# Transformer layers with latent, grouped, differential and stick-breaking attention

A Trainium2 kernel in Tile, and a series of changes to it. Each change is traced through the code, then its result is given.

Activations and weights are split into high and low `F32R` parts, and TensorE sums their products in four PSUM tiles of 1024 columns under tag `ps`. Softmax attention runs through `pipeline`, which scores and exponentiates items a fixed number of steps ahead of the item that it turns. `Item` and `DiffItem` take a row maximum on VectorE, apply `Exp` on ScalarE, transpose on TensorE, and copy the result to SBUF. A `Pair` or `DiffHead` collects the items of one unit, and its `finish` scales the product with the values and hands it on. Tile derives waits from tile accesses and grants the slots of each tag in first-write order: twelve for `U`, seven for `M`, two for `sd`, four for `ps`.

## The inputs

The reference program's inputs, by name, type and shape:

~~~text
x: float32 [1, 512, 1024]
c: float32 [1, 1024]
ctx: float32 [1, 256, 1024]
c_ctx: float32 [1024]
w_ada: float32 [2, 1024, 6144]
b_ada: float32 [2, 6144]
w_in: float32 [2, 1024, 4896]
b_gate: float32 [2, 3072]
mla_q_g: float32 [2, 256]
mla_kv_g: float32 [2, 256]
w_uq: float32 [2, 256, 768]
w_uk: float32 [2, 256, 512]
w_uv: float32 [2, 256, 512]
gqa_q_g: float32 [2, 64]
gqa_k_g: float32 [2, 64]
w_fo: float32 [2, 512, 1024]
w_mo: float32 [2, 512, 1024]
w_go: float32 [2, 512, 1024]
w_o: float32 [2, 1024, 1024]
ln1_g: float32 [2, 1024]
ln1_b: float32 [2, 1024]
w1: float32 [2, 1024, 4096]
w2: float32 [2, 4096, 1024]
ln2_g: float32 [2, 1024]
ln2_b: float32 [2, 1024]
mem_2: float32 [1, 256, 1024]
positions_2: int32 [1, 512]
a_norm_2: float32 [1, 1024]
a_w_in_2: float32 [1, 1024, 3584]
a_q_norm_2: float32 [1, 64]
a_k_norm_2: float32 [1, 64]
a_lambda_q1_2: float32 [1, 64]
a_lambda_k1_2: float32 [1, 64]
a_lambda_q2_2: float32 [1, 64]
a_lambda_k2_2: float32 [1, 64]
a_subln_2: float32 [1, 128]
a_w_out_2: float32 [1, 1024, 1024]
kv_norm_2: float32 [1024]
w_kv_shared_2: float32 [1024, 1536]
b_norm_2: float32 [1, 1024]
b_w_in_2: float32 [1, 1024, 2048]
b_w_out_2: float32 [1, 1024, 1024]
mem_norm_2: float32 [2, 1024]
mem_w_kv_2: float32 [2, 1024, 512]
mem_q_norm_2: float32 [2, 64]
mem_k_norm_2: float32 [2, 64]
~~~

## The kernel

This version passes the check below. Parts that the changes do not touch are left out, as marked.

~~~python
import math
from contextlib import ExitStack
import numpy as np
import concourse.bass as bass
import concourse.tile as tile
from concourse import mybir
F32 = mybir.dt.float32
F32R = mybir.dt.float32r
I32 = mybir.dt.int32
AF = mybir.ActivationFunctionType
ALU = mybir.AluOpType
AX = mybir.AxisListType
P = 128
S = 512
C = 256
T = S + C
D = 1024
EPS = 1e-6
ALPHA = math.sqrt(2.0)
WU = 1040
UW = 3072
NEG = -1.0e30
class Builder:
    def __init__(self, nc, tc, ctx, aps, wspecs):
        self.nc, self.tc, self.aps, self.wspecs = nc, tc, aps, wspecs
        self.n = 0
        self.woff, self.placed, self.ready = 0, {}, {}
        self.cst = ctx.enter_context(tc.tile_pool(name="cst", bufs=1))
        self.wp = ctx.enter_context(tc.tile_pool(name="wp", bufs=3))
        self.big = ctx.enter_context(tc.tile_pool(name="big", bufs=12))
        self.mid = ctx.enter_context(tc.tile_pool(name="mid", bufs=7))
        self.sm = ctx.enter_context(tc.tile_pool(name="sm", bufs=6))
        self.psx = ctx.enter_context(ExitStack())
        self.open_ps()
        self.dr = ctx.enter_context(tc.tile_pool(name="dr", bufs=1, space=bass.MemoryType.DRAM))
        self.flip = 0
    def open_ps(self, n=4):
        self.psx.close()
        self.psn = 4096 // n
        self.psp = self.psx.enter_context(self.tc.tile_pool(name=self.nm("ps"), bufs=n, space=bass.MemoryType.PSUM))
    def nm(self, s):
        self.n += 1
        return f"{s}{self.n}"
    def U(self, shape, dt=F32, name="u"):
        return self.view(self.big.tile([P, UW], dt, tag="U", name=self.nm(name)), shape)
# ... lines 46 to 54 left out
    def M(self, shape, dt=F32, name="m"):
        return self.view(self.mid.tile([P, T], dt, tag="M", name=self.nm(name)), shape)
    def bvec(self, src, spread=True):
        n = src.shape[-1]
        t = self.sm.tile([P, 128], F32, tag="bv", bufs=2, name=self.nm("bv"))
        self.nc.sync.dma_start(t[:, :n], src.partition_broadcast(P) if spread else src)
        return t[:, :n]
    def sml(self, n, name="s"):
        return self.sm.tile([P, n], F32, tag=f"s{n}", name=self.nm(name))
    def ps(self):
        return self.psp.tile([P, 1024], F32, tag="ps", bufs=4, name=self.nm("ps"))
    def stream(self, name, l, r0, nch, c0, nc_):
# ... lines 67 to 73 left out
        raw = self.wp.tile([P, WU], F32, tag="raw", name=self.nm("raw"))
        self.nc.sync.dma_start(raw[:, :n], self.aps["wts"][o:o + P * n].rearrange("(p n) -> p n", p=P))
        return raw[:, :n]
    def weights(self, name, l, r0, nch, c0, nc_, gain=None):
# ... lines 78 to 83 left out
        hi = self.wp.tile([P, 1024], F32R, tag="whi", bufs=2, name=self.nm("whi"))
        lo = self.wp.tile([P, 1024], F32R, tag="wlo", bufs=2, name=self.nm("wlo"))
# ... lines 86 to 102 left out
    def ahead(self, *a):
        self.ready[a[:6]] = self.weights(*a)
    def mm(self, out, a, b, start, stop, **kw):
        self.nc.tensor.matmul(out, a, b, start=start, stop=stop, **kw)
# ... lines 107 to 117 left out
    def evac_copy(self, out, in_):
        self.flip2 = getattr(self, "flip2", 0) + 1
        if self.flip2 % 2:
            self.nc.scalar.copy(out, in_)
        else:
            self.nc.vector.tensor_copy(out, in_)
    def hilo(self, hi, lo, src, scale=None):
        nc = self.nc
        if scale is None:
            nc.scalar.copy(hi, src)
            nc.vector.tensor_tensor(lo, src, hi.bitcast(F32), ALU.subtract)
        else:
            nc.scalar.activation(hi, src, AF.Copy, scale=scale)
            nc.vector.scalar_tensor_tensor(lo, src, scale, hi.bitcast(F32), ALU.mult, ALU.subtract)
# ... lines 132 to 136 left out
    def bn_half(self, t, half):
        if half == 0:
            self.bst[t] = self.sm.tile([P, 2, 6], F32, tag="bst", name=self.nm("bst"))
        self.nc.vector.bn_stats(self.bst[t][:, half, :], self.xs[t][:, half * 512:half * 512 + 512])
    def sum_of(self, t, i):
        if i != 1:
            self.st[t] = self.sm.tile([P, 8], F32, tag="st", bufs=12, name=self.nm("st"))
        return self.st[t][:, i % 2:i % 2 + 1]
    def ln_stats(self, t, parts=2):
# ... lines 146 to 158 left out
        junk = self.mid.tile([P, D], mybir.dt.bfloat16, tag="M", name=self.nm("junk"))
# ... lines 160 to 174 left out
    def groups(streams):
        return [[0, 1, 2, 3], [4, 5]] if 1 in streams else [[0, 1], [2, 3]]
    def modulated(self, groups, l, m, early=False):
        nc = self.nc
        w = P * sum(len(g) for g in groups)
# ... lines 180 to 215 left out
    def fm(self, p, w, k, act, streams, start, stop, segs=None):
        if segs is None:
            segs = [(0, S)] * (0 in streams) + [(S, T)] * (1 in streams)
        for i, (x, y) in enumerate(((0, 0), (0, 1), (1, 0))):
            for a, b in segs:
                self.mm(p[:, a:b], w[x][:, k[0], k[1]], act[y][:, a:b], start and i == 0, stop and i == 2)
    def load_state(self, nt):
        us = [self.U([P, 3, D], F32, "xs") for _ in range(2)]
        self.xs = [us[t // 3][:, t % 3, :] for t in range(nt)]
        for t in range(nt):
            self.nc.sync.dma_start(self.xs[t], self.xsrc[t])
    def save_state(self, nt):
        self.xsrc = [self.xd[t] for t in range(nt)]
        for t in range(nt):
            self.nc.scalar.dma_start(self.xd[t], self.xs[t])
    def consts0(self):
        nc, aps, cst = self.nc, self.aps, self.cst
        cc = self.sm.tile([P, 8, 2], F32, tag="cc", bufs=1, name="cc")
        nc.sync.dma_start(cc, aps["cc"])
        self.cT = cst.tile([P, 8, 32], F32, name="cT")
        nc.vector.memset(self.cT, 0.0)
        nc.scalar.activation(self.cT[:, :, 0:2], cc, AF.Silu)
        pick = cst.tile([P, 33], F32, name="pick")
# ... lines 239 to 241 left out
        self.ident = cst.tile([P, P], F32, name="ident")
        nc.sync.dma_start(self.ident, aps["ident"])
        self.mhalf = cst.tile([P, 16], F32, name="mhalf")
# ... lines 245 to 247 left out
        self.gd = self.dr.tile([24, P, T], F32, name="gd")
        self.xd = self.dr.tile([4, P, D], F32, name="xd")
        self.od = self.dr.tile([3, P, 4, T], F32, name="od")
        self.md = self.dr.tile([2, 2, 2, D], F32, name="md")
    def consts(self):
        nc, aps, cst = self.nc, self.aps, self.cst
        self.ropem = cst.tile([P, 2, 4, 16], F32, name="ropem")
        nc.sync.dma_start(self.ropem, aps["ropem"])
        self.ropeg = cst.tile([P, 2, 4, 32], F32, name="ropeg")
        nc.sync.dma_start(self.ropeg, aps["ropeg"])
        self.cols = cst.tile([P, aps["cols"].shape[1]], F32, name="cols")
# ... lines 259 to 261 left out
        t = cst.tile([P, 5, P], F32R, name="smasks")
# ... lines 263 to 266 left out
        cdh, cdl = (cst.tile([P, 256], F32R, name=n) for n in ("cdh", "cdl"))
        self.hilo(cdh, cdl, raw)
        self.dft_cd = (cdh, cdl)
    def ada(self, l, steps, quick=False):
        nc = self.nc
        if 0 in steps:
            self.modc[l] = self.cst.tile([P, 2, 6, 8], F32, name=f"modc{l}")
        def total(acc, sums):
            p = self.ps()
            for i in range(4):
# ... lines 277 to 280 left out
        def turn(j, acc):
            m, h = j // 2, j % 2
            q = self.ps()
            nc.tensor.transpose(q[:, 0:P], acc, self.ident)
            mc = self.modc[l][:, :, m, 4 * h:4 * h + 4]
            nc.vector.tensor_scalar(mc, q[:, 0:P].rearrange("p (i r) -> p r i", i=4)[:, 0:2, :], float(m in (1, 4)), None,
                                    ALU.add)
            if m in (2, 5):
                for i in range(4):
                    c = h * 512 + i * P
                    nc.sync.dma_start(self.md[l, m // 3, :, c:c + P], acc[32 * i:32 * i + 2, :])
# ... lines 292 to 382 left out
    def fourier(self, l, f, streams):
# ... lines 384 to 389 left out
        for hi, lo, src in ((hiC, loC, self.aps["dft_c"]), (hiS, loS, self.aps["dft_s"])):
            raw = self.wp.tile([P, WU], F32, tag="raw", name=self.nm("raw"))
# ... lines 392 to 395 left out
        for g in range(4):
# ... lines 397 to 408 left out
            for s in streams:
# ... lines 410 to 419 left out
                pc = self.M([P, T], F32, "pc")
                nc.scalar.activation(pc[:, 0:half + 1], p[:, 0:half + 1], AF.Copy, scale=sc)
                o = out[:, t0 * P:t0 * P + 2 * half]
                nc.vector.scalar_tensor_tensor(o[:, 0:half], p[:, 512:512 + half], -sc, pc[:, 0:half],
                                               ALU.mult, ALU.add)
                nc.vector.scalar_tensor_tensor(o[:, half + 1:][:, ::-1], p[:, 513:512 + half], sc, pc[:, 1:half],
                                               ALU.mult, ALU.add)
                nc.vector.tensor_copy(o[:, half:half + 1], pc[:, half:half + 1])
# ... lines 428 to 435 left out
    def along(gen, other, n):
        for x in gen:
            for _ in range(n):
                next(other, None)
            yield x
        yield from other
    @staticmethod
    def drain(gen):
        for _ in gen:
            pass
    def exp_ln(self):
        self.tc.keep_in_program_order(self.nc.scalar.preload_act_table_set("natural_log_exp_and_others"))
    def pipeline(self, groups, fill=iter(()), before=iter(()), after=iter(()), every=1):
        depth, items, owner, plan, made = 2, [], [], {}, []
        def make(i):
            unit = groups[i][1]()
            made.append(unit)
            for x in unit.items():
                owner.append(i)
                items.append(x)
        for piece in groups[0][0]:
            piece()
            next(before, None)
        make(0)
        for x in items[:depth]:
            x.score()
            next(before, None)
        self.drain(before)
        self.exp_ln()
        for x in items[:depth]:
            x.exps()
        k = 0
        while k <= len(items):
            i = owner[k] if k < len(items) else len(groups)
            if (k == 0 or i != owner[k - 1]) and i + 1 < len(groups):
                pieces = groups[i + 1][0] + [lambda i=i: make(i + 1)]
                room = max(len(items) - depth - k, 0)
                for j, piece in enumerate(pieces):
                    plan.setdefault(k + (j * room) // len(pieces) if j + 1 < len(pieces) else k + room, []).append(piece)
            due = plan.pop(k, [])
            early = due if k + depth >= len(items) else []
            for piece in early:
                piece()
            new = items[k + depth] if k + depth < len(items) else None
            if new:
                new.score()
            if k < len(items):
                items[k].turn()
            if new:
                new.exps()
            for piece in due[len(early):]:
                piece()
            if k % every == 0:
                next(fill, None)
            if i + 1 >= len(groups) and not new:
                next(after, None)
            if k and (k == len(items) or i != owner[k - 1]):
                made[owner[k - 1]].finish()
            k += 1
    def mla(self, l, ckv, cq, kvs, streams):
        nc = self.nc
        w = T if 1 in streams else S
        tiles = list(range(w // P))
        segs = [(0, S, 0, 6)] + [(S, C, 4, 2)] * (1 in streams)
        st = {}
        def vals():
            v = st["v"] = self.U([P, 6, 512], F32, "vm")
            for pr, p in self.tok([2], "w_uv", l, 0, 512, ckv, list(range(6))):
                self.evac_copy(v[:, pr[0]:pr[0] + 2, :], p)
        def group(hp):
            hg = hp // 2
            def qproj():
                q = st["q"] = self.U([P, 6, 4, 96], F32, "q")
                for pr, p in self.tok([2], "w_uq", l, hg * 384, 384, cq, tiles):
                    nc.scalar.activation(q[:, pr[0]:pr[0] + 2].rearrange("p t h d -> p t (h d)"),
                                         p[:, :, 0:384], AF.Copy, scale=96 ** -0.5)
                for t in range(4):
                    self.rope(q[:, t, :, 64:96], self.ropem[:, 0, t, :], self.ropem[:, 1, t, :], 4, 16)
            def keys():
                if hp % 2 == 0:
                    st["wk"] = self.weights("w_uk", l, 0, 2, hg * 256, 256)
                pk = self.ps()
                for c in range(2):
                    self.fm(pk, st["wk"], (c, slice((hp % 2) * P, (hp % 2) * P + P)), ckv[c], (0, 1), c == 0, c == 1)
                if hp < 2:
                    st[hp] = [self.U([P, 4, T], F32R, "kq") for _ in range(2)]
                    for z in st[hp]:
                        nc.vector.tensor_copy(z[64:96, 0:2, :], kvs[0:32, 2:4, :])
                else:
                    st[hp] = st[hp - 2]
                for h in range(2):
                    z = st[hp][h]
                    self.hilo(z[0:64, 0, :], z[0:64, 1, :], pk[64 * h:64 * h + 64, :T])
            def queries(h):
                z = st[hp][h]
                pq = self.heads_T([(t, st["q"][:, t, 2 * (hp % 2) + h, :]) for t in tiles], 96)
                self.hilo(z[0:96, 2, :w], z[0:96, 3, :w], pq[0:96, :w])
            pieces = [qproj] * (hp % 2 == 0) + [keys, lambda: queries(0), lambda: queries(1)]
            def pair():
                z, v = st[hp], st["v"]
                mx = [[(z[h][0:96, 2, :], z[h][0:96, 0, :]), (z[h][0:96, 2, :], z[h][0:96, 1, :]),
                       (z[h][0:96, 3, :], z[h][0:96, 0, :])] for h in range(2)]
                vv = [v[:, :, (2 * hp + h) * 64:(2 * hp + h) * 64 + 64] for h in range(2)]
                def done(o):
                    if hp < 3:
                        nc.sync.dma_start(self.od[1, :, hp, :w], o)
                    else:
                        self.last = o
                return Pair(self, mx, vv, segs, done)
            return pieces, pair
        return [group(hp) for hp in range(4)], vals
    def rope(self, x, cos, sin, nh, n):
        nc = self.nc
        c = cos.unsqueeze(1).to_broadcast([P, nh, n])
        s = sin.unsqueeze(1).to_broadcast([P, nh, n])
        a, b = x[:, :, 0:n], x[:, :, n:2 * n]
        m, k = self.M([P, 2, nh, n], F32, "rp"), self.M([P, 2, nh, n], F32, "rq")
        nc.vector.tensor_tensor(m[:, 0], a, c, ALU.mult)
        nc.vector.tensor_tensor(m[:, 1], b, s, ALU.mult)
        nc.vector.tensor_tensor(k[:, 0], a, s, ALU.mult)
        nc.vector.tensor_tensor(k[:, 1], b, c, ALU.mult)
        nc.vector.tensor_tensor(a, m[:, 0], m[:, 1], ALU.subtract)
        nc.vector.tensor_tensor(b, k[:, 0], k[:, 1], ALU.add)
    def head_rms(self, x, nh, d, scale):
        nc = self.nc
        sq = self.M([P, nh, d], F32, "sq")
        nc.scalar.activation(sq, x, AF.Square)
        ss = self.sml(nh, "ss")
        nc.vector.tensor_reduce(ss, sq, AX.X, ALU.add)
        k = 1.0 / (scale * scale)
        ve = self.sml(nh, "ve")
        nc.vector.tensor_scalar(ve, ss, k / d, k * EPS, ALU.mult, ALU.add)
        r = self.sml(nh, "rs")
        nc.gpsimd.tensor_tensor(r, ve, self.mhalf[:, :nh], ALU.pow)
        return r.unsqueeze(2).to_broadcast([P, nh, d])
    def head_norm(self, x, nh, d, scale):
        self.nc.vector.tensor_tensor(x, x, self.head_rms(x, nh, d, scale), ALU.mult)
# ... lines 573 to 577 left out
    def shift(self, out, in_):
        self.nc.scalar.dma_start(out.bitcast(F32), in_.bitcast(F32))
# ... lines 580 to 594 left out
    def stacked(q, k):
        return [(q, k[0]), (q, k[1])]
    def gqa(self, l, qg, kg, vg, streams):
# ... lines 598 to 600 left out
        st = {}
        def group(hp):
            def keys():
                uk = self.U([P, 2, 2, T], F32R, "gk")
                st["k"] = [(uk[:, h, 0, :], uk[:, h, 1, :]) for h in range(2)]
                self.stack_k([(t, kg[:, t, :]) for t in range(6)], st["k"], T)
            def queries():
                uq = self.U([P, 2, T], F32R, "qs")
                st[hp] = [uq[:, h, :] for h in range(2)]
                self.stack_q([(t, qg[:, t, hp * P:hp * P + P]) for t in tiles], st[hp], w, [hp // 2 * 64] * 2)
            def pair():
                kv = hp // 2
                mx = [self.stacked(st[hp][h], st["k"][kv]) for h in range(2)]
                done = lambda o: self.nc.sync.dma_start(self.od[2, :, hp, :w], o)
                return Pair(self, mx, [vg[:, :, kv * 64:kv * 64 + 64]] * 2, segs, done)
            return [keys] * (hp == 0) + [queries], pair
        return [group(hp) for hp in range(4)]
    def kv_q(self, l, hT, streams, rest, hook):
# ... lines 619 to 670 left out
        return r, gq, [lambda: latent("ckv", ckr, ssk, 6, "mla_kv_g"), lambda: latent("cq", cqr, ssq, nq, "mla_q_g")]
    def norm_T(self, raw, ss, nt, gain):
        nc = self.nc
        ve = self.sml(6, "ve")
# ... lines 675 to 684 left out
    def project(self, l, streams):
# ... lines 686 to 697 left out
        def room():
            act.append((self.U([P, 4, w], F32R, "ohi"), self.U([P, 4, w], F32R, "olo")))
        def product(jp, i):
            wt = self.weights(branches[i][1], l, 0, 4, jp * 256, 256)
            ps = [self.ps() for _ in range(2)]
# ... lines 703 to 741 left out
        self.mixed = [(mh[j // 4][:, j % 4, :], ml[j // 4][:, j % 4, :]) for j in range(8)]
    def residual(self, p, pr, half, gate, first, last):
        nc = self.nc
        for j, t in enumerate(pr):
# ... lines 746 to 754 left out
    def w_o(self, l, mix, streams):
# ... lines 756 to 760 left out
        return hT, self.into_x("w_o", l, 0, mix, groups, gate, g, b, parts, True)
    def into_x(self, name, l, base, acts, groups, gate, g, b, parts, first=False):
        for i, grp in enumerate(groups):
            for half in range(2):
# ... lines 765 to 775 left out
        return parts[1]
    def mlp(self, l, streams, hT, rest, fill, parts):
        nc = self.nc
        w = T if 1 in streams else S
# ... lines 780 to 783 left out
        for fb in range(8):
            ahi, alo = self.U([P, 4, w], F32R, "ahi"), self.U([P, 4, w], F32R, "alo")
            unit = lambda fp, h: self.weights("w1", l, h * 512, 4, fb * 512 + fp * 256, 256)
            def product(pab, h, wt, g=None):
                for k, p in enumerate(pab):
                    for c in range(4):
# ... lines 790 to 899 left out
    def first(self):
# ... lines 901 to 904 left out
        return self.layer(1, *self.layer(0, hT, (), hook))
    def rms_T(self, xs, groups, gain, own=False):
        nc = self.nc
        w = P * sum(len(g) for g in groups)
# ... lines 909 to 934 left out
    def mem_kv(self, l):
        nc = self.nc
        r = {}
        def norm():
            u = self.U([P, 2, D], F32, "mem")
            nc.sync.dma_start(u, self.aps["mem_2"].rearrange("o (t p) d -> p (o t) d", p=P))
            r["h"], (r["part"],) = self.rms_T([u[:, t, :] for t in range(2)], [[0, 1]], self.col("mem_norm_2", l), True)
            next(r["part"])
        def product():
            (_, p), = self.tok([2, 2, 2, 2], "mem_w_kv_2", l, 0, 512, r["h"], [0, 1])
            km, vm = self.M([P, 2, 256], F32, "km"), self.U([P, 2, 256], F32, "vm")
# ... lines 946 to 952 left out
            r["km"] = km
        def stack():
            ks = r["k"] = self.U([P, 8, 256], F32R, "ks")
            for hp in range(2):
                self.stack_k([(t, r["km"][:, t, hp * P:hp * P + P]) for t in range(2)],
                             [(ks[:, 4 * hp + 2 * h, :], ks[:, 4 * hp + 2 * h + 1, :]) for h in range(2)], C)
        return lambda: (r["k"], r["v"]), [norm, lambda: self.drain(r["part"]), product, stack]
    def mem_q(self, l, qm):
        nc = self.nc
        g = self.bvec(self.aps["mem_q_norm_2"][l]).unsqueeze(1).to_broadcast([P, 4, 64])
        qs = [qm[:, t, :].rearrange("p (h d) -> p h d", h=4) for t in range(4)]
        rs = [self.head_rms(q, 4, 64, 0.125) for q in qs]
        for q, r in zip(qs, rs):
            nc.vector.tensor_tensor(q, q, r, ALU.mult)
            nc.vector.tensor_tensor(q, q, g, ALU.mult)
    def mem_groups(self, qm, ks, vm, done):
        def group(hp):
            q = []
            def queries():
                u = self.U([P, 2, S], F32R, "mqs")
                q.extend(u[:, h, :] for h in range(2))
                self.stack_q([(t, qm[:, t, hp * P:hp * P + P]) for t in range(4)], q, S)
            def pair():
                k = [(ks[:, 4 * hp + 2 * h, :], ks[:, 4 * hp + 2 * h + 1, :]) for h in range(2)]
                mx = [self.stacked(q[h], k[h]) for h in range(2)]
                vv = [vm[:, :, (2 * hp + h) * 64:(2 * hp + h) * 64 + 64] for h in range(2)]
                return Pair(self, mx, vv, [(0, S, 0, 2)], lambda o: done(hp, o))
            return [queries], pair
        return [group(hp) for hp in range(2)]
    def rope_tables(self):
        nc, sm = self.nc, self.sm
        n = 32
        def t(dt=F32):
            return sm.tile([P, n], dt, tag="rt", bufs=8, name=self.nm("rt"))
        pos = sm.tile([P, 4], I32, tag="pos", bufs=1, name="pos")
        nc.sync.dma_start(pos, self.aps["pos"])
        pf = sm.tile([P, 4], F32, tag="posf", bufs=1, name="posf")
        nc.vector.tensor_copy(pf, pos)
        inv = sm.tile([P, 8], F32, tag="inv", bufs=1, name="inv")
# ... lines 992 to 1022 left out
        hp = sm.tile([P, 1], F32, tag="hp", bufs=1, name="hp")
        nc.vector.memset(hp, math.pi / 2)
        self.rsin = sm.tile([P, 4, 8], F32, tag="rsin", bufs=1, name="rsin")
        self.rcos = sm.tile([P, 4, 8], F32, tag="rcos", bufs=1, name="rcos")
        nc.scalar.activation(self.rsin.rearrange("p t f -> p (t f)"), r, AF.Sin)
        nc.scalar.activation(self.rcos.rearrange("p t f -> p (t f)"), a, AF.Sin, bias=hp, scale=-1.0)
    def lam_(self):
        nc = self.nc
        e = []
        for i in (1, 2):
            a, b = (self.bvec(self.aps[f"a_lambda_{x}{i}_2"][0]) for x in "qk")
            m = self.sm.tile([P, 64], F32, tag="lm", bufs=2, name=self.nm("lm"))
# ... lines 1035 to 1039 left out
        lam = self.sm.tile([P, 1], F32, tag="lam", bufs=1, name="lam")
# ... lines 1041 to 1044 left out
    def tok_to(self, name, l, c0, ncol, hT, out, gain=None, tiles=(0, 1, 2, 3)):
        step = 384 if ncol % 384 == 0 else 256
        units = [2, 2, 2, 2] if step == 384 else [4, 4]
        def piece(o):
            for pr, p in self.tok(units, name, l, c0 + o, step, hT, tiles, 0, gain):
                if callable(out):
                    out(pr, o, p[:, :, 0:step])
                else:
                    self.evac_copy(out[:, pr[0]:pr[0] + 2, o:o + step], p[:, :, 0:step])
        return [lambda o=o: piece(o) for o in range(0, ncol, step)]
    def fm_cols(self, name, l, c0, nblk, hT, evac, gain=None):
        def piece(b):
            pa, pb = self.ps(), self.ps()
            for h in range(2):
                wt = self.weights(name, l, h * 512, 4, c0 + b * P, 256, gain)
                for k, p in enumerate((pa, pb)):
                    for c in range(4):
                        self.fm(p, wt, (c, slice(k * P, k * P + P)), hT[h * 4 + c], (0,), h == 0 and c == 0, h == 1 and c == 3)
            evac(b, pa)
            evac(b + 1, pb)
# ... lines 1065 to 1094 left out
    def gate_cols(self, name, c0, nblk, hT, g0, gain=None):
        def gate(b, p):
            t = self.M([P, T], F32, "gm")
            self.nc.scalar.activation(t[:, :S], p[:, :S], AF.Silu)
            self.nc.scalar.dma_start(self.gd[g0 + b, :, :S], t[:, :S])
        return self.fm_cols(name, 0, c0, nblk, hT, gate, gain)
# ... lines 1101 to 1110 left out
    def block_a(self, hT, rest):
        nc = self.nc
        w = "a_w_in_2"
        q, k = (self.U([P, 4, 768], F32, n) for n in "qk")
        v = self.U([P, 24, P], F32, "v").rearrange("p (t h) d -> p t h d", t=4)
        for grp in self.groups((0,)):
            for piece in self.tok_to(w, 0, 0, 768, hT, q, None, grp):
                piece()
            self.drain(rest)
        self.save_state(4)
        for piece in self.tok_to(w, 0, 768, 768, hT, k):
            piece()
        def post(t):
            zs = [x[:, t, :].rearrange("p (h d) -> p h d", h=12) for x in (q, k)]
            rs = [self.head_rms(z, 12, 64, sc) for z, sc in zip(zs, (0.125, 1.0))]
            for z, r, name in zip(zs, rs, ("a_q_norm_2", "a_k_norm_2")):
                nc.vector.tensor_tensor(z, z, r, ALU.mult)
                g = self.bvec(self.aps[name][0]).unsqueeze(1).to_broadcast([P, 12, 64])
                nc.vector.tensor_tensor(z, z, g, ALU.mult)
                self.rope(z[:, :, 0:16], self.rcos[:, t, :], self.rsin[:, t, :], 12, 8)
        posts = [lambda t=t: post(t) for t in range(4)]
        def silu(pr, o, p):
            t = self.M([P, 2, 384], F32, "sg")
            nc.scalar.activation(t, p, AF.Silu)
            nc.scalar.dma_start(self.gd[2 + pr[0]:4 + pr[0], :, o:o + 384].rearrange("t p n -> p t n"), t)
        def values(pr, o, p):
            for j, t in enumerate(pr):
                self.evac_copy(v[:, t, o // P:o // P + 3, 0:P], p[:, j, :].rearrange("p (h d) -> p h d", d=P))
        mem, mem_pieces = self.mem_kv(0)
        qm = []
        def qmp():
            qm.append(self.U([P, 4, 256], F32, "qm"))
            for piece in self.tok_to(w, 0, 2304, 256, hT, qm[0]):
                piece()
        sil = self.tok_to(w, 0, 2560, 768, hT, silu)
        v0, v1 = self.tok_to(w, 0, 1536, 768, hT, values)
        norm, flip, product, stack = mem_pieces
        for piece in (norm, qmp, flip, v0, product, lambda: self.mem_q(0, qm[0]), posts[0], sil[0], stack, posts[1], posts[2],
                      sil[1], posts[3]):
            piece()
        before = (f() for f in self.gate_cols(w, 3328, 2, hT, 0))
        o = []
        st, y = {}, [None] * 8
        def stacks(hp, c):
            if c == 0:
                us = [self.U([P, 6, S], F32R, "dqk") for _ in range(2)]
                z = [us[i // 6][:, i % 6, :] for i in range(12)]
                st[hp] = [[z[2 * cc:2 * cc + 2] for cc in range(2)],
                          [[z[4 + 4 * cc + 2 * g:6 + 4 * cc + 2 * g] for g in range(2)] for cc in range(2)]]
            sl = slice(c * 384 + hp * P, c * 384 + hp * P + P)
            self.stack_q([(t, q[:, t, sl]) for t in range(4)], st[hp][0][c], S)
            self.stack_k([(t, k[:, t, sl]) for t in range(4)], st[hp][1][c], S)
        def group(hd):
            hp, h = hd // 2, hd % 2
            def head():
                qs, ks = ([st[hp][x][c][h] for c in range(2)] for x in range(2))
                return DiffHead(self, qs, ks, v[:, :, hd, :], self.nlam, out(hd), lambda z: norm(hd, z))
            pieces = [lambda: stacks(hp + h, 1 - h)] * (hd < 5)
            if hd == 5:
                pieces += [lambda: self.mem_y(y, 0)] + [lambda j=j: chunk(j) for j in range(3)]
            return pieces, head
        def out(hd):
            if not hd:
                o.append(self.U([P, 4, 768], F32, "o"))
            return o[0][:, :, hd * P:(hd + 1) * P]
        def norm(hd, z):
            g = self.bvec(self.aps["a_subln_2"][0]).unsqueeze(1).to_broadcast([P, 4, P])
            sg = self.M([P, 4, P], F32, "sg")
            nc.sync.dma_start(sg, self.gd[2:6, :, hd * P:(hd + 1) * P].rearrange("t p n -> p t n"))
            nc.gpsimd.tensor_tensor(sg, sg, g, ALU.mult)
            nc.gpsimd.tensor_tensor(z, z, self.head_rms(z, 4, P, 1.0 - LAMBDA_INIT), ALU.mult)
            nc.gpsimd.tensor_tensor(z, z, sg, ALU.mult)
        def chunk(j):
            p = self.heads_T([(t, o[0][:, t, j * P:(j + 1) * P]) for t in range(4)], P)
            y[j] = self.y_chunk(j)
            self.hilo(*y[j], p[:, :S])
        memory = self.mem_groups(qm[0], *mem(), self.mem_out)
        memory[1][0].append(lambda: stacks(0, 0))
        self.pipeline(memory + [group(hd) for hd in range(6)], (f() for f in [v1]), before)
        for j in range(3, 5):
            chunk(j)
        self.load_state(4)
        xT, parts = self.rms_T(self.xs, self.groups((0,)), None)
        return xT, self.out_proj("a_w_out_2", y, parts, lambda: chunk(5))
    def block_b(self, xT, rest):
        nc = self.nc
        gk, gb = self.col("kv_norm_2"), self.col("b_norm_2")
        v = self.U([P, 4, 768], F32, "v")
        qm = self.U([P, 4, 256], F32, "qm")
        w = "b_w_in_2"
        mem, mem_pieces = self.mem_kv(1)
        vs = lambda grp: self.tok_to("w_kv_shared_2", None, 768, 768, xT, v, gk, grp)
        for piece in vs((0, 1)):
            piece()
        self.drain(rest)
        vs((2, 3))[0]()
        self.save_state(4)
        products = self.tok_to(w, 0, 768, 256, xT, qm, gb) + self.gate_cols(w, 1024, 8, xT, 0, gb)
        norm, flip, product, stack = mem_pieces
        for piece in (norm, products[0], flip, products[1], lambda: self.mem_q(1, qm), product, products[2], products[3], stack):
            piece()
        y = [None] * 8
        sb, preps = self.stick_breaking(xT, gk, gb, v, y, lambda: self.mem_y(y, 6))
        idle = [lambda: None] * 2
        fill = vs((2, 3))[1:] + idle + preps[:1] + idle + preps[1:]
        self.pipeline(self.mem_groups(qm, *mem(), self.mem_out), (f() for f in fill), (f() for f in products[4:]))
        sb()
        self.load_state(4)
        self.out_proj("b_w_out_2", y)
    def stick_breaking(self, xT, gk, gb, v, y, first):
# ... lines 1221 to 1223 left out
        def bank(tag):
            return self.psp.tile([P, S], F32, tag=tag, bufs=6 if tag == "z" else 2, name=self.nm(tag))
# ... lines 1226 to 1244 left out
        def place(b, u):
            t = z[u][(2, 0, 1, 0)[b]]
            o = (0, 128, 0, 0)[b]
            return t[:, o:o + S - b * P]
# ... lines 1249 to 1291 left out
        def make(hp, g):
            y[hp] = self.y_chunk(hp)
            self.hilo(*y[hp], g[:, :S])
        def run():
# ... lines 1296 to 1315 left out
            self.open_ps()
        return run, [lambda i=i: prep(0, i, self.ps()[:, 0:S]) for i in (1, 0)]
    def second(self, hT, rest):
        self.block_b(*self.block_a(hT, rest))
LAMBDA_INIT = 0.8 - 0.6 * math.exp(-0.3 * 0)
def two_pi_parts():
    from fractions import Fraction
    x = 2 * Fraction("3.14159265358979323846264338327950288419716939937510582097494459")
    out = []
    for _ in range(7):
        e = math.floor(math.log2(float(x)))
        c = Fraction(math.floor(x / Fraction(2) ** (e - 11))) * Fraction(2) ** (e - 11)
        out.append(float(c))
        x -= c
    return out
TWO_PI = two_pi_parts()
class Pair:
    def __init__(self, b, mx, v, segs, done):
        self.b, self.mx, self.v, self.segs, self.done = b, mx, v, segs, done
        self.w = sum(s[1] for s in segs)
        self.eT = {}
        self.sums = b.sm.tile([P, 6, 2], F32, tag="se", bufs=3, name=b.nm("se"))
    def items(self):
        out = []
        for i, (q0, nq, c0, nch) in enumerate(self.segs):
            tiles = range(q0 // P, (q0 + nq) // P)
            if nch > 2:
                out += [Item(self, i, [h], t) for h in range(2) for t in tiles]
            else:
                out += [Item(self, i, [0, 1], t) for t in tiles]
        return out
    def turned(self, i, hs):
        b, (_, nq, _, nch) = self.b, self.segs[i]
        key = i, hs[0]
        if key not in self.eT:
            if i:
                e = [b.M([P, nch, nq], F32, "ec").unsqueeze(1) for _ in hs]
            elif len(hs) > 1:
                u = b.U([P, 2, nch, nq], F32, "eT")
                e = [u[:, h:h + 1] for h in hs]
                e.append(u)
            else:
                e = [b.U([P, nch, nq], F32, "eT").unsqueeze(1)]
            for h, x in zip(hs, e):
                self.eT[i, h] = x
            self.eT[i, "all"] = e[2:]
        return self.eT[i, "all"] or [self.eT[i, h] for h in hs]
    def finish(self):
        b, nc, w = self.b, self.b.nc, self.w
        nt = w // P
        r = b.sm.tile([P, 6, 2], F32, tag="re", bufs=2, name=b.nm("re"))
        nc.vector.reciprocal(r[:, :nt, :], self.sums[:, :nt, :])
        u, v = b.M([P, 6, 2, 64], F32, "ru"), b.M([P, T], F32, "ov")[:, :w]
        nc.gpsimd.tensor_copy(u[:, :nt], r[:, :nt, :].unsqueeze(3).to_broadcast([P, nt, 2, 64]))
        p = b.ps()
        for t in range(nt):
            nc.tensor.transpose(p[:, t * P:(t + 1) * P], u[:, t].rearrange("p h n -> p (h n)"), b.ident)
        nc.scalar.copy(v, p[:, :w])
        o = b.ps()
        for i, (q0, nq, c0, nch) in enumerate(self.segs):
            for c in range(nch):
                for h in range(2):
                    b.mm(o[64 * h:64 * h + 64, q0:q0 + nq], self.v[h][:, c0 + c, :], self.eT[i, h][:, 0, c, :],
                         c == 0, c == nch - 1, tile_position=(0, 64 * h))
        nc.vector.tensor_tensor(v, o[:, :w], v, ALU.mult)
        self.done(v)
class Item:
    def __init__(self, pair, i, hs, t):
        self.p, self.i, self.hs, self.t = pair, i, hs, t
        _, _, self.c0, self.nch = pair.segs[i]
    def score(self):
        b, n = self.p.b, self.nch * P
        p = self.ps = b.ps()
        k0 = self.c0 * P
        for j, h in enumerate(self.hs):
            mx = self.p.mx[h]
            for a in range(0, n, 512):
                m = min(512, n - a)
                for x, (q, k) in enumerate(mx):
                    b.mm(p[:, j * n + a:j * n + a + m], q[:, self.t * P:(self.t + 1) * P], k[:, k0 + a:k0 + a + m], x == 0,
                         x == len(mx) - 1)
        nh = len(self.hs)
        self.st = b.sm.tile([P, 2], F32, tag="sx", bufs=5, name=b.nm("sx"))
        b.nc.vector.tensor_reduce(self.st[:, 0:nh], p[:, :nh * n].rearrange("p (h n) -> p h n", h=nh), AX.X, ALU.max,
                                  negate=True)
    def exps(self):
        b, n, nh, s = self.p.b, self.nch * P, len(self.hs), self.st
        nc = b.nc
        self.e = b.M([P, T], F32, "e")
        for j in range(nh):
            h = self.hs[j]
            nc.scalar.activation(self.e[:, j * n:(j + 1) * n], self.ps[:, j * n:(j + 1) * n], AF.Exp, bias=s[:, j:j + 1],
                                 accum_out=self.p.sums[:, self.t, h:h + 1])
    def turn(self):
        b, n = self.p.b, self.nch
        p = b.ps()
        for c in range(len(self.hs) * n):
            b.nc.tensor.transpose(p[:, c * P:(c + 1) * P], self.e[:, c * P:(c + 1) * P], b.ident)
        out = self.p.turned(self.i, self.hs)
        q0 = self.t * P - self.p.segs[self.i][0]
        w = len(self.hs) // len(out) * n
        for j, o in enumerate(out):
            b.evac_copy(o[:, :, :, q0:q0 + P], p[:, j * w * P:(j + 1) * w * P].rearrange("p (h c q) -> p h c q", c=n, q=P))
class DiffHead:
    def __init__(self, b, q, k, v, nlam, out, done):
        self.b, self.v, self.nlam, self.out, self.done = b, v, nlam, out, done
        self.mx = [b.stacked(q[c], k[c]) for c in range(2)]
        self.e = self.pv = None
        self.st = b.sm.tile([P, 4, 2, 4], F32, tag="sd", bufs=2, name=b.nm("sd"))
    def items(self):
        return [DiffItem(self, (0, 1), 0, {1: 0, 0: 512}), DiffItem(self, (2,), 768, {2: 0}), DiffItem(self, (3,), 1536, {3: 0})]
    def finish(self):
        b, nc = self.b, self.b.nc
        r = self.st[:, 2, 0, :].unsqueeze(2).to_broadcast([P, 4, P])
        nc.vector.tensor_tensor(self.out, self.pv.rearrange("p (t d) -> p t d", t=4), r, ALU.mult)
        self.done(self.out)
class DiffItem:
    def __init__(self, head, ts, a, at):
        self.p, self.ts, self.a, self.at = head, ts, a, at
    def score(self):
        b = self.p.b
        p = self.ps = b.ps()
        for t in self.ts:
            n = (t + 1) * P
            for c in range(2):
                o = p[:, self.at[t] + (512 if t == 2 else n) * c:][:, :n]
                for i, (q, k) in enumerate(self.p.mx[c]):
                    b.mm(o, q[:, t * P:(t + 1) * P], k[:, :n], i == 0, False)
                b.mm(o[:, n - P:], b.identr, b.cmask, False, True)
        for t in self.ts:
            n = (t + 1) * P
            x = p[:, self.at[t]:]
            x = x.rearrange("p (c n) -> p c n", c=2)[:, :, :n] if t > 1 else x[:, :2 * n].rearrange("p (c n) -> p c n", c=2)
            b.nc.vector.tensor_reduce(self.p.st[:, 0, :, t], x, AX.X, ALU.max, negate=True)
    def place(self, t, c):
        n = (t + 1) * P
        a = self.a + self.at[t] + n * c
        return self.p.e[:, a:a + n]
    def exps(self):
        h, b = self.p, self.p.b
        nc, st = b.nc, h.st
        if h.e is None:
            h.e = b.U([P, 2560], F32, "e")
        for t in self.ts:
            n = (t + 1) * P
            for c in range(2):
                x = self.ps[:, self.at[t] + (512 if t == 2 else n) * c:][:, :n]
                nc.scalar.activation(self.place(t, c), x, AF.Exp, bias=st[:, 0, c, t:t + 1], accum_out=st[:, 1, c, t:t + 1])
        a, z = self.ts[0], self.ts[-1] + 1
        nc.vector.reciprocal(st[:, 2, :, a:z], st[:, 1, :, a:z])
        nc.vector.scalar_tensor_tensor(st[:, 3, 0, a:z], st[:, 2, 1, a:z], h.nlam, st[:, 1, 0, a:z], ALU.mult, ALU.mult)
        for t in self.ts:
            x, y = self.place(t, 0), self.place(t, 1)
            nc.vector.scalar_tensor_tensor(x, y, st[:, 3, 0, t:t + 1], x, ALU.mult, ALU.add)
    def turn(self):
        h, b = self.p, self.p.b
        p, n = b.ps(), 0
        for t in self.ts:
            for c in range(t + 1):
                b.nc.tensor.transpose(p[:, n * P:(n + 1) * P], self.place(t, 0)[:, c * P:(c + 1) * P], b.ident)
                n += 1
        w = self.w = b.M([P, n, P], F32, "wT")
        b.evac_copy(w, p[:, :n * P].rearrange("p (c q) -> p c q", c=n))
        if h.pv is None:
            h.pv = b.ps()[:, 0:S]
        n = 0
        for t in self.ts:
            for c in range(t + 1):
                b.mm(h.pv[:, t * P:(t + 1) * P], w[:, n, :], h.v[:, c, :], c == 0, c == t)
                n += 1
def shape_tables():
    out = {}
    out["ident"] = np.eye(P, dtype=np.float32)
    tok = np.arange(S)
    rows, cols = (tok // 64).astype(np.float32), (tok % 64).astype(np.float32)
    for name, d in (("ropem", 32), ("ropeg", 64)):
        n = d // 4
        fr = np.power(np.float32(10000.0), (-np.arange(n, dtype=np.float32) / np.float32(n))).astype(np.float32)
        ang = np.concatenate([rows[:, None] * fr, cols[:, None] * fr], -1).astype(np.float64)
        t = np.stack([np.cos(ang), np.sin(ang)]).astype(np.float32)
        out[name] = np.ascontiguousarray(t.reshape(2, 4, P, d // 2).transpose(2, 0, 1, 3))
    k = np.arange(S)
# ... lines 1498 to 1503 left out
    i = np.arange(P)
    sm = np.stack([np.eye(P), np.where(i[:, None] < i[None, :], 0.0, NEG),
                   np.where(i[:, None] >= i[None, :], -1.0, 0.0), -np.ones((P, P)),
                   np.where(i[:, None] >= i[None, :], 0.0, NEG)])
    out["smasks"] = np.ascontiguousarray(sm.astype(np.float32).transpose(1, 0, 2))
    inv = np.power(np.float32(500000.0), -np.arange(0, 16, 2, dtype=np.float32) / np.float32(16)).astype(np.float32)
    out["inv2"] = np.ascontiguousarray(np.broadcast_to(inv, (P, 8)))
    return out
COLS = ("b_gate", "mla_q_g", "mla_kv_g", "a_norm_2", "kv_norm_2", "b_norm_2", "mem_norm_2")
ROWS = ("x", "ctx", "gqa_k_g", "gqa_q_g", "ln1_g", "ln1_b", "ln2_g", "ln2_b", "mem_2", "a_q_norm_2", "a_k_norm_2",
        "a_lambda_q1_2", "a_lambda_k1_2", "a_lambda_q2_2", "a_lambda_k2_2", "a_subln_2", "mem_q_norm_2", "mem_k_norm_2")
MATS = ("w_ada", "w_in", "w_uq", "w_uk", "w_uv", "w_fo", "w_mo", "w_go", "w_o", "w1", "w2", "a_w_in_2", "a_w_out_2",
# ... lines 1516 to 1541 left out
def build(inputs):
# ... lines 1543 to 1546 left out
    aps = {k: nc.dram_tensor(f"in_{k}", a.shape, mybir.dt.from_np(a.dtype), kind="ExternalInput").ap()
           for k, a in arrays.items()}
    size = sum(i[k].size for k in MATS)
    aps["wts"] = nc.dram_tensor("in_wts", (size,), F32, kind="ExternalInput").ap()
    aps["out"] = nc.dram_tensor("out_0_dram", (1, S, D), F32, kind="ExternalOutput").ap()
# ... lines 1552 to 1567 left out
~~~

## The check

Each version is built for the chip and then run in the instruction-level simulator with its race detector on. The run must end, and the outputs must be finite and agree with the reference within bounds. A version can fail by a data race (a PSUM bank conflict among them), a semaphore race, a deadlock, NaN or inf, wrong values, a read of memory that it has not written, or a refusal by the build. The simulator fills memory that was never written with NaN and refuses most reads of bytes that still belong to an earlier tile. Tile gives a tile its slot at its first write; tiles of one tag take their slots in the order in which the code first writes them, while other ready work may be reordered; a deadlock over slots is found when the kernel is built.

## Change 1, to the kernel above

~~~diff
--- before.py
+++ after.py
@@ -445,8 +445,8 @@
             pass
     def exp_ln(self):
         self.tc.keep_in_program_order(self.nc.scalar.preload_act_table_set("natural_log_exp_and_others"))
-    def pipeline(self, groups, fill=iter(()), before=iter(()), after=iter(()), every=1):
-        depth, items, owner, plan, made = 2, [], [], {}, []
+    def pipeline(self, groups, fill=iter(()), before=iter(()), after=iter(()), depth=2):
+        items, owner, plan, made = [], [], {}, []
         def make(i):
             unit = groups[i][1]()
             made.append(unit)
@@ -477,20 +477,22 @@
             for piece in early:
                 piece()
             new = items[k + depth] if k + depth < len(items) else None
+            over = [made[owner[k - 1]]] if k and (k == len(items) or i != owner[k - 1]) else []
+            if over and over[0].soon:
+                over.pop().finish()
             if new:
                 new.score()
             if k < len(items):
                 items[k].turn()
             if new:
                 new.exps()
+            for unit in over:
+                unit.finish()
             for piece in due[len(early):]:
                 piece()
-            if k % every == 0:
-                next(fill, None)
+            next(fill, None)
             if i + 1 >= len(groups) and not new:
                 next(after, None)
-            if k and (k == len(items) or i != owner[k - 1]):
-                made[owner[k - 1]].finish()
             k += 1
     def mla(self, l, ckv, cq, kvs, streams):
         nc = self.nc
@@ -1118,17 +1120,17 @@
                 piece()
             self.drain(rest)
         self.save_state(4)
+        def post(i, t):
+            z = (q, k)[i][:, t, :].rearrange("p (h d) -> p h d", h=12)
+            nc.vector.tensor_tensor(z, z, self.head_rms(z, 12, 64, (0.125, 1.0)[i]), ALU.mult)
+            g = self.bvec(self.aps[("a_q_norm_2", "a_k_norm_2")[i]][0]).unsqueeze(1).to_broadcast([P, 12, 64])
+            nc.vector.tensor_tensor(z, z, g, ALU.mult)
+            self.rope(z[:, :, 0:16], self.rcos[:, t, :], self.rsin[:, t, :], 12, 8)
+        posts = iter([lambda i=i, t=t: post(i, t) for i in range(2) for t in range(4)])
         for piece in self.tok_to(w, 0, 768, 768, hT, k):
             piece()
-        def post(t):
-            zs = [x[:, t, :].rearrange("p (h d) -> p h d", h=12) for x in (q, k)]
-            rs = [self.head_rms(z, 12, 64, sc) for z, sc in zip(zs, (0.125, 1.0))]
-            for z, r, name in zip(zs, rs, ("a_q_norm_2", "a_k_norm_2")):
-                nc.vector.tensor_tensor(z, z, r, ALU.mult)
-                g = self.bvec(self.aps[name][0]).unsqueeze(1).to_broadcast([P, 12, 64])
-                nc.vector.tensor_tensor(z, z, g, ALU.mult)
-                self.rope(z[:, :, 0:16], self.rcos[:, t, :], self.rsin[:, t, :], 12, 8)
-        posts = [lambda t=t: post(t) for t in range(4)]
+            next(posts)()
+            next(posts)()
         def silu(pr, o, p):
             t = self.M([P, 2, 384], F32, "sg")
             nc.scalar.activation(t, p, AF.Silu)
@@ -1145,8 +1147,8 @@
         sil = self.tok_to(w, 0, 2560, 768, hT, silu)
         v0, v1 = self.tok_to(w, 0, 1536, 768, hT, values)
         norm, flip, product, stack = mem_pieces
-        for piece in (norm, qmp, flip, v0, product, lambda: self.mem_q(0, qm[0]), posts[0], sil[0], stack, posts[1], posts[2],
-                      sil[1], posts[3]):
+        for piece in (norm, qmp, next(posts), flip, v0, next(posts), product, lambda: self.mem_q(0, qm[0]), next(posts), sil[0],
+                      stack, next(posts), sil[1]):
             piece()
         before = (f() for f in self.gate_cols(w, 3328, 2, hT, 0))
         o = []
@@ -1186,7 +1188,7 @@
             self.hilo(*y[j], p[:, :S])
         memory = self.mem_groups(qm[0], *mem(), self.mem_out)
         memory[1][0].append(lambda: stacks(0, 0))
-        self.pipeline(memory + [group(hd) for hd in range(6)], (f() for f in [v1]), before)
+        self.pipeline(memory + [group(hd) for hd in range(6)], (f() for f in [v1]), before, depth=3)
         for j in range(3, 5):
             chunk(j)
         self.load_state(4)
@@ -1330,6 +1332,7 @@
     return out
 TWO_PI = two_pi_parts()
 class Pair:
+    soon = False
     def __init__(self, b, mx, v, segs, done):
         self.b, self.mx, self.v, self.segs, self.done = b, mx, v, segs, done
         self.w = sum(s[1] for s in segs)
@@ -1343,6 +1346,7 @@
                 out += [Item(self, i, [h], t) for h in range(2) for t in tiles]
             else:
                 out += [Item(self, i, [0, 1], t) for t in tiles]
+        out[-1].last = True
         return out
     def turned(self, i, hs):
         b, (_, nq, _, nch) = self.b, self.segs[i]
@@ -1360,13 +1364,15 @@
                 self.eT[i, h] = x
             self.eT[i, "all"] = e[2:]
         return self.eT[i, "all"] or [self.eT[i, h] for h in hs]
+    def summed(self):
+        b, nt = self.b, self.w // P
+        r = b.sm.tile([P, 6, 2], F32, tag="re", bufs=2, name=b.nm("re"))
+        b.nc.vector.reciprocal(r[:, :nt, :], self.sums[:, :nt, :])
+        self.u = b.M([P, 6, 2, 64], F32, "ru")
+        b.nc.gpsimd.tensor_copy(self.u[:, :nt], r[:, :nt, :].unsqueeze(3).to_broadcast([P, nt, 2, 64]))
     def finish(self):
         b, nc, w = self.b, self.b.nc, self.w
-        nt = w // P
-        r = b.sm.tile([P, 6, 2], F32, tag="re", bufs=2, name=b.nm("re"))
-        nc.vector.reciprocal(r[:, :nt, :], self.sums[:, :nt, :])
-        u, v = b.M([P, 6, 2, 64], F32, "ru"), b.M([P, T], F32, "ov")[:, :w]
-        nc.gpsimd.tensor_copy(u[:, :nt], r[:, :nt, :].unsqueeze(3).to_broadcast([P, nt, 2, 64]))
+        nt, u, v = w // P, self.u, b.M([P, T], F32, "ov")[:, :w]
         p = b.ps()
         for t in range(nt):
             nc.tensor.transpose(p[:, t * P:(t + 1) * P], u[:, t].rearrange("p h n -> p (h n)"), b.ident)
@@ -1380,6 +1386,7 @@
         nc.vector.tensor_tensor(v, o[:, :w], v, ALU.mult)
         self.done(v)
 class Item:
+    last = False
     def __init__(self, pair, i, hs, t):
         self.p, self.i, self.hs, self.t = pair, i, hs, t
         _, _, self.c0, self.nch = pair.segs[i]
@@ -1416,7 +1423,10 @@
         w = len(self.hs) // len(out) * n
         for j, o in enumerate(out):
             b.evac_copy(o[:, :, :, q0:q0 + P], p[:, j * w * P:(j + 1) * w * P].rearrange("p (h c q) -> p h c q", c=n, q=P))
+        if self.last:
+            self.p.summed()
 class DiffHead:
+    soon = True
     def __init__(self, b, q, k, v, nlam, out, done):
         self.b, self.v, self.nlam, self.out, self.done = b, v, nlam, out, done
         self.mx = [b.stacked(q[c], k[c]) for c in range(2)]
~~~

The change adds a `depth` argument to `pipeline`, sets it to three in `block_a`, moves `finish` earlier, splits `Pair.summed` out of it, and spreads the q and k `post` steps. Two things are to be checked: whether the two `sd` slots suffice for every `DiffHead` in flight at that depth, and whether `ru`, held from the last `Item.turn` until `Pair.finish`, fits the seven `M` slots.

`sd` has `bufs=2`. A head first writes it in the `tensor_reduce` of `score` and last reads it in the `tensor_tensor` of `finish`. A head has three items, so at its first item `room` is 3 - 3 = 0, `make(i + 1)` runs as an early piece, and `new` is the next head's first item. Three heads meet in that step. `soon = True` sends the oldest through `over.pop().finish()` before `new.score()`. Its `pv` was completed by the `(3,)` item's turn one step before, and `o` is first written ahead of the new head's `e`, so nothing it needs is coded later. Its slot comes free, and two suffice.

`ru` is written in the last item's `turn` and read in the next step's `finish`, which precedes the remaining due pieces. In `block_a` the `M` tiles that the printed lines hold then are three `e`, `ru` and `ov`: five of seven. At the default depth a pair with a context segment holds two `e`, two `ec`, `ru` and `ov`, six.

Verdict: it passes the check.

Result: the version passed the check.

## Change 2, on top of change 1

~~~diff
--- before.py
+++ after.py
@@ -477,22 +477,19 @@
             for piece in early:
                 piece()
             new = items[k + depth] if k + depth < len(items) else None
-            over = [made[owner[k - 1]]] if k and (k == len(items) or i != owner[k - 1]) else []
-            if over and over[0].soon:
-                over.pop().finish()
             if new:
                 new.score()
             if k < len(items):
                 items[k].turn()
             if new:
                 new.exps()
-            for unit in over:
-                unit.finish()
             for piece in due[len(early):]:
                 piece()
             next(fill, None)
             if i + 1 >= len(groups) and not new:
                 next(after, None)
+            if k and (k == len(items) or i != owner[k - 1]):
+                made[owner[k - 1]].finish()
             k += 1
     def mla(self, l, ckv, cq, kvs, streams):
         nc = self.nc
@@ -1332,7 +1329,6 @@
     return out
 TWO_PI = two_pi_parts()
 class Pair:
-    soon = False
     def __init__(self, b, mx, v, segs, done):
         self.b, self.mx, self.v, self.segs, self.done = b, mx, v, segs, done
         self.w = sum(s[1] for s in segs)
@@ -1413,6 +1409,8 @@
             h = self.hs[j]
             nc.scalar.activation(self.e[:, j * n:(j + 1) * n], self.ps[:, j * n:(j + 1) * n], AF.Exp, bias=s[:, j:j + 1],
                                  accum_out=self.p.sums[:, self.t, h:h + 1])
+        if self.last:
+            self.p.summed()
     def turn(self):
         b, n = self.p.b, self.nch
         p = b.ps()
@@ -1423,10 +1421,7 @@
         w = len(self.hs) // len(out) * n
         for j, o in enumerate(out):
             b.evac_copy(o[:, :, :, q0:q0 + P], p[:, j * w * P:(j + 1) * w * P].rearrange("p (h c q) -> p h c q", c=n, q=P))
-        if self.last:
-            self.p.summed()
 class DiffHead:
-    soon = True
     def __init__(self, b, q, k, v, nlam, out, done):
         self.b, self.v, self.nlam, self.out, self.done = b, v, nlam, out, done
         self.mx = [b.stacked(q[c], k[c]) for c in range(2)]
@@ -1479,15 +1474,16 @@
             nc.vector.scalar_tensor_tensor(x, y, st[:, 3, 0, t:t + 1], x, ALU.mult, ALU.add)
     def turn(self):
         h, b = self.p, self.p.b
-        p, n = b.ps(), 0
+        if h.pv is None:
+            x = b.ps()
+            h.pv, h.turned = x[:, 0:S], x[:, S:]
+        p, n = h.turned, 0
         for t in self.ts:
             for c in range(t + 1):
                 b.nc.tensor.transpose(p[:, n * P:(n + 1) * P], self.place(t, 0)[:, c * P:(c + 1) * P], b.ident)
                 n += 1
         w = self.w = b.M([P, n, P], F32, "wT")
         b.evac_copy(w, p[:, :n * P].rearrange("p (c q) -> p c q", c=n))
-        if h.pv is None:
-            h.pv = b.ps()[:, 0:S]
         n = 0
         for t in self.ts:
             for c in range(t + 1):
~~~

The change puts every `finish` at the end of its `pipeline` step, calls `summed` from `Item.exps`, and keeps `h.pv` and `h.turned` in one `ps` tile. Two things are to be checked: whether `sd` and `U` slots can be granted in first-write order when `score` and `exps` precede an older head's `finish`, and whether `ru`, now written earlier, fits the `M` slots.

A head has three items and `depth=3` makes `room` 0, so at head 1's first item head 2 is made early. The code order of that step is head 2's `score`, head 1's `turn`, head 2's `exps`, and only then `made[owner[k - 1]].finish()` for head 0. Heads 0 and 1 hold both `sd` slots, so the `tensor_reduce` in head 2's `score` waits until head 0's `finish` has read `self.st[:, 2, 0, :]`. That `finish` makes the first write of `o`, a `U` tile. Head 2's `e` is a `U` tile first written earlier in the code, so `o` must wait behind it even if slots are free. The `Exp` that writes `e` takes its bias from head 2's `sd`. The circle is `sd` to `finish` to `o` to `e` to `sd`.

`ps` then fills: two head tiles and two score tiles of head 2 stay held, and its third score gets none. `ru` is no obstacle: two `ru`, three `e` and one `ov` are six of seven `M` slots. The build cannot finish the schedule.

Verdict: it deadlocks.

Result: the version deadlocked.

~~~text
DeadlockException: Deadlock detected!
Tile whi3686_22655 (needed by I-22657, InstTensorCopy from kernel.py::98) is waiting for a slot of tag 'whi' of pool 'wp' (bufs=2); all of that tag's slots are held by whi3680_22615, whi3683_22635.
Tile raw3696_22723 (needed by I-22724, InstDMACopy from kernel.py::75) is waiting for a slot of tag 'raw' of pool 'wp' (bufs=3); all of that tag's slots are held by raw3685_22653, raw3689_22680, raw3692_22700.
Tile ps3587_22128 (needed by I-22129, InstMatmult from kernel.py::106) is waiting for a slot of tag 'ps' of pool 'ps1' (bufs=4); all of that tag's slots are held by ps3558_21951, ps3575_22058, ps3576_22073, ps3585_22107.
[cut]
~~~

## Change 3, on top of change 1

~~~diff
--- before.py
+++ after.py
@@ -1479,15 +1479,16 @@
             nc.vector.scalar_tensor_tensor(x, y, st[:, 3, 0, t:t + 1], x, ALU.mult, ALU.add)
     def turn(self):
         h, b = self.p, self.p.b
-        p, n = b.ps(), 0
+        if h.pv is None:
+            x = b.ps()
+            h.pv, h.turned = x[:, 0:S], x[:, S:]
+        p, n = h.turned, 0
         for t in self.ts:
             for c in range(t + 1):
                 b.nc.tensor.transpose(p[:, n * P:(n + 1) * P], self.place(t, 0)[:, c * P:(c + 1) * P], b.ident)
                 n += 1
         w = self.w = b.M([P, n, P], F32, "wT")
         b.evac_copy(w, p[:, :n * P].rearrange("p (c q) -> p c q", c=n))
-        if h.pv is None:
-            h.pv = b.ps()[:, 0:S]
         n = 0
         for t in self.ts:
             for c in range(t + 1):
~~~

The change gives each `DiffHead` one `ps` tile, with `h.pv` in its first 512 columns and the transposes of all three items in the rest, `h.turned`. Two things are to be checked: whether each item's transposes fit `h.turned` and wait for the previous `evac_copy`, and whether the transposes leave the sums accumulated in `h.pv` intact until `finish` reads them.

A `ps` tile has 1024 fp32 columns, two 2 KiB banks, so `x[:, 0:S]` is one bank and `x[:, S:]` the other. The items `(0, 1)`, `(2,)` and `(3,)` make 3, 3 and 4 transposes of 128 columns: 384, 384 and 512, and the last fills `h.turned` exactly. The next item's transposes overwrite columns that the previous `evac_copy` reads, an overlap inside one tile that Tile orders with a wait. The products read `w`, an `M` tile, and never `h.turned`.

The Trainium skill's page "PSUM — Partial Sum Buffer" states that a matmul with `first_mm` clears written-bits only in the bank that it writes, and clears no data. The transposes write the other bank. Inside the `h.pv` bank each `t` has its own 128 columns, and its group from `c == 0` to `c == t` is issued whole before the next `t` starts, so a later start clears bits of finished columns and leaves their sums. At the first step of a head after head 0, one old tile, one new tile and one score tile use at most three of four `ps` slots.

Verdict: it passes the check.

Result: the version passed the check.

## Change 4, on top of change 3

~~~diff
--- before.py
+++ after.py
@@ -477,22 +477,19 @@
             for piece in early:
                 piece()
             new = items[k + depth] if k + depth < len(items) else None
-            over = [made[owner[k - 1]]] if k and (k == len(items) or i != owner[k - 1]) else []
-            if over and over[0].soon:
-                over.pop().finish()
             if new:
                 new.score()
             if k < len(items):
                 items[k].turn()
             if new:
                 new.exps()
-            for unit in over:
-                unit.finish()
             for piece in due[len(early):]:
                 piece()
             next(fill, None)
             if i + 1 >= len(groups) and not new:
                 next(after, None)
+            if k and (k == len(items) or i != owner[k - 1]):
+                made[owner[k - 1]].finish()
             k += 1
     def mla(self, l, ckv, cq, kvs, streams):
         nc = self.nc
@@ -1332,7 +1329,6 @@
     return out
 TWO_PI = two_pi_parts()
 class Pair:
-    soon = False
     def __init__(self, b, mx, v, segs, done):
         self.b, self.mx, self.v, self.segs, self.done = b, mx, v, segs, done
         self.w = sum(s[1] for s in segs)
@@ -1413,6 +1409,8 @@
             h = self.hs[j]
             nc.scalar.activation(self.e[:, j * n:(j + 1) * n], self.ps[:, j * n:(j + 1) * n], AF.Exp, bias=s[:, j:j + 1],
                                  accum_out=self.p.sums[:, self.t, h:h + 1])
+        if self.last:
+            self.p.summed()
     def turn(self):
         b, n = self.p.b, self.nch
         p = b.ps()
~~~

The change drops `soon` handling from `pipeline`, calls `finish` at the end of each step for all units, and adds a `summed` call in `Item.exps` beside the one in `Item.turn`. Two things are to be checked: whether `Pair.finish` gets a valid `ru` with `summed` called twice under the `M` and `re` slot limits, and whether `sd` and `U` slots are obtainable when `score` and `exps` precede `DiffHead.finish`.

For a pair's last item, `exps` now calls `summed` after every `Exp` of the pair has added to `sums`, and `turn` calls it again on the same sums. The second call rebinds `self.u`, so `finish` transposes the second `ru`. The first has no reader and is released after its own `tensor_copy`; each `re` tile is read only by the copy that follows it, so two slots serve. With three `e`, one `ov` and both pairs' `ru`, `M` holds six of seven.

At head 1's first item `room` is 0 and head 2 is made early in that step. The step runs head 2's `score`, head 1's `turn`, head 2's `exps`, and last head 0's `finish`. Heads 0 and 1 own the two `sd` slots, so head 2's `tensor_reduce` waits for that `finish`. It must make the first write of `o`, whose turn in tag `U` comes after head 2's `e`. The `Exp` that first writes `e` takes its bias from the `sd` still waiting. `sd`, `finish`, `o` and `e` wait in a ring, and the build deadlocks.

Verdict: it deadlocks.

Result: the version deadlocked.

~~~text
DeadlockException: Deadlock detected!
Tile whi3722_22727 (needed by I-22729, InstTensorCopy from kernel.py::98) is waiting for a slot of tag 'whi' of pool 'wp' (bufs=2); all of that tag's slots are held by whi3716_22687, whi3719_22707.
Tile raw3732_22795 (needed by I-22796, InstDMACopy from kernel.py::75) is waiting for a slot of tag 'raw' of pool 'wp' (bufs=3); all of that tag's slots are held by raw3721_22725, raw3725_22752, raw3728_22772.
Tile ps3623_22200 (needed by I-22201, InstMatmult from kernel.py::106) is waiting for a slot of tag 'ps' of pool 'ps1' (bufs=4); all of that tag's slots are held by ps3594_22023, ps3611_22130, ps3612_22145, ps3621_22179.
[cut]
~~~

## Change 5, on top of change 3

~~~diff
--- before.py
+++ after.py
@@ -477,17 +477,14 @@
             for piece in early:
                 piece()
             new = items[k + depth] if k + depth < len(items) else None
-            over = [made[owner[k - 1]]] if k and (k == len(items) or i != owner[k - 1]) else []
-            if over and over[0].soon:
-                over.pop().finish()
             if new:
                 new.score()
             if k < len(items):
                 items[k].turn()
             if new:
                 new.exps()
-            for unit in over:
-                unit.finish()
+            if k and (k == len(items) or i != owner[k - 1]):
+                made[owner[k - 1]].finish()
             for piece in due[len(early):]:
                 piece()
             next(fill, None)
@@ -1332,7 +1329,6 @@
     return out
 TWO_PI = two_pi_parts()
 class Pair:
-    soon = False
     def __init__(self, b, mx, v, segs, done):
         self.b, self.mx, self.v, self.segs, self.done = b, mx, v, segs, done
         self.w = sum(s[1] for s in segs)
@@ -1426,7 +1422,6 @@
         if self.last:
             self.p.summed()
 class DiffHead:
-    soon = True
     def __init__(self, b, q, k, v, nlam, out, done):
         self.b, self.v, self.nlam, self.out, self.done = b, v, nlam, out, done
         self.mx = [b.stacked(q[c], k[c]) for c in range(2)]
~~~

The change removes `soon` and `over`, so every unit's `finish` runs after `new.exps()` and before the remaining due pieces. Two things are to be checked: whether the first writes of `sd`, the head's `e` and `o` can all get slots when a new head's `score` and `exps` precede an older head's `finish`, and whether the four `ps` slots cover the `h.pv` tiles now held longer.

`out(0)` calls `self.U` for `o` when head 0 is made, but the slot is given at the first write, the `tensor_tensor` in head 0's `finish`. That call now stands after `new.exps()` in head 1's first step, where `room` is 0 and `new` is head 2's first item. In code order, then, head 2 first writes `sd` in `score` and `e` in `exps`, and `o` comes third. Both `sd` slots belong to heads 0 and 1. Head 2's `tensor_reduce` waits for head 0's, which is released once `finish` has read it. `finish` cannot write `o` until `e`, ahead of it in tag `U`, has its slot. `e` is first written by an `Exp` whose bias lies in head 2's `sd`. The ring is closed.

By count alone `ps` would do: head 0's tile, head 1's tile and one score tile are three of four, since each score tile is freed by its own `exps`. With head 2's `exps` stopped, its first two score tiles stay, all four slots are held, and its third `score` waits too.

Verdict: it deadlocks.

Result: the version deadlocked.

~~~text
DeadlockException: Deadlock detected!
Tile raw3696_22723 (needed by I-22724, InstDMACopy from kernel.py::75) is waiting for a slot of tag 'raw' of pool 'wp' (bufs=3); all of that tag's slots are held by raw3685_22653, raw3689_22680, raw3692_22700.
Tile whi3686_22655 (needed by I-22657, InstTensorCopy from kernel.py::98) is waiting for a slot of tag 'whi' of pool 'wp' (bufs=2); all of that tag's slots are held by whi3680_22615, whi3683_22635.
Tile ps3587_22128 (needed by I-22129, InstMatmult from kernel.py::106) is waiting for a slot of tag 'ps' of pool 'ps1' (bufs=4); all of that tag's slots are held by ps3558_21951, ps3575_22058, ps3576_22073, ps3585_22107.
[cut]
~~~
